# Load phase of the stream step: ScalarE warm-up and per-token sums of squares, and the PSUM placement of the gain transpose

A Trainium2 kernel in raw Bass, reviewed for correctness before it was run.

## The reference

~~~python
import math
import jax, jax.numpy as jnp
from jax import lax
import numpy as np
D_MODEL = 1024
BATCH = 1
SEQ = 1024
DEPTH = 2
DEC_BATCH = 1
DEC_SEQ = 32
PAST_LEN = 512
CHUNK = 64
QBLOCK = 128
N_A = DEPTH // 2
N_B = DEPTH - N_A
H_A = 8
DK_A = D_MODEL // (2 * H_A)
DV_A = D_MODEL // H_A
QK_A = H_A * DK_A
V_A = H_A * DV_A
IN_A = 2 * QK_A + 2 * V_A + 2 * H_A
H_B = 8
HD_B = D_MODEL // (2 * H_B)
K_B = H_B * 2 * HD_B
V_B = H_B * 2 * HD_B
Q_B = H_B * 2 * HD_B
D_FF = 4 * D_MODEL
EPS = 1e-6
NEG_INF = -1e30
kernel_name = 'yoco_mlstm_diffattn_stream_step'
def rmsnorm(x, g):
    xf = x.astype(jnp.float32)
    y = xf * lax.rsqrt(jnp.mean(xf * xf, axis=-1, keepdims=True) + EPS)
    return (y * g.astype(jnp.float32)).astype(x.dtype)
def sqrelu_mlp(x, w_up, w_down):
    return jnp.square(jax.nn.relu(x @ w_up)) @ w_down
def lambda_init(layer_idx):
    return 0.8 - 0.6 * math.exp(-0.3 * layer_idx)
def mlstm_chunk(carry, inp):
    c0, n0, m0 = carry
    q, k, v, li, lf = inp
    seg = q.shape[1]
    fcum = jnp.cumsum(lf, axis=1).transpose(0, 2, 1)
    li_t = li.transpose(0, 2, 1)
    causal = jnp.tril(jnp.ones((seg, seg), dtype=bool))
    dmat = jnp.where(causal, fcum[..., :, None] - fcum[..., None, :] + li_t[..., None, :], NEG_INF)
    a = fcum + m0[..., None]
    m = jnp.maximum(a, jnp.max(dmat, axis=-1))
    s = jnp.einsum('blhd,bshd->bhls', q, k) * jnp.exp(dmat - m[..., None])
    inter = jnp.exp(a - m)
    num = jnp.einsum('bhls,bshe->bhle', s, v) + inter[..., None] * jnp.einsum('blhd,bhde->bhle', q, c0)
    qn = jnp.sum(s, axis=-1) + inter * jnp.einsum('blhd,bhd->bhl', q, n0)
    h = num / jnp.maximum(jnp.abs(qn), jnp.exp(-m))[..., None]
    m_last = m[..., -1]
    w_last = jnp.exp(dmat[..., -1, :] - m_last[..., None])
    decay = jnp.exp(a[..., -1] - m_last)
    c1 = decay[..., None, None] * c0 + jnp.einsum('bhs,bshd,bshe->bhde', w_last, k, v)
    n1 = decay[..., None] * n0 + jnp.einsum('bhs,bshd->bhd', w_last, k)
    return (c1, n1, m_last), h.transpose(0, 2, 1, 3)
def mlstm_mixer(xn, w_in, b_i, b_f, g_h, w_out, state0, seg):
    bsz, seqlen, _ = xn.shape
    proj = xn @ w_in
    q, k, v, o, ig, fg = jnp.split(proj, [QK_A, 2 * QK_A, 2 * QK_A + V_A, 2 * QK_A + 2 * V_A,
                                          2 * QK_A + 2 * V_A + H_A], axis=-1)
    f32 = jnp.float32
    q = q.astype(f32).reshape(bsz, seqlen, H_A, DK_A)
    k = k.astype(f32).reshape(bsz, seqlen, H_A, DK_A) * (DK_A ** -0.5)
    v = v.astype(f32).reshape(bsz, seqlen, H_A, DV_A)
    li = ig.astype(f32) + b_i.astype(f32)
    lf = jax.nn.log_sigmoid(fg.astype(f32) + b_f.astype(f32))
    nc = seqlen // seg
    def to_chunks(t):
        return jnp.moveaxis(t.reshape((bsz, nc, seg) + t.shape[2:]), 1, 0)
    carry0 = (state0[0].astype(f32), state0[1].astype(f32), state0[2].astype(f32))
    state, h = lax.scan(mlstm_chunk, carry0, (to_chunks(q), to_chunks(k), to_chunks(v), to_chunks(li), to_chunks(lf)))
    h = jnp.moveaxis(h, 0, 1).reshape(bsz, seqlen, H_A, DV_A)
    h = rmsnorm(h, g_h.reshape(H_A, DV_A)).reshape(bsz, seqlen, V_A) * jax.nn.sigmoid(o.astype(f32))
    return h.astype(xn.dtype) @ w_out, state
def diff_attn_core(q, k, v, qpos, kpos, lam):
    s = jnp.einsum('bqhcd,bkhcd->bchqk', q.astype(jnp.float32), k.astype(jnp.float32)) * (HD_B ** -0.5)
    allowed = (kpos[None, :] // CHUNK) <= (qpos[:, None] // CHUNK)
    p = jax.nn.softmax(jnp.where(allowed, s, NEG_INF), axis=-1)
    w = p[:, 0] - lam * p[:, 1]
    return jnp.einsum('bhqk,bkhe->bqhe', w, v.astype(jnp.float32))
def diff_attn_mixer(xn, k, v, w_q, lq1, lk1, lq2, lk2, g_sub, w_o, lam_init, qpos, kpos, blocked):
    bsz, seqlen, _ = xn.shape
    f32 = jnp.float32
    q = (xn @ w_q).reshape(bsz, seqlen, H_B, 2, HD_B)
    lam = (jnp.exp(jnp.sum(lq1.astype(f32) * lk1.astype(f32)))
           - jnp.exp(jnp.sum(lq2.astype(f32) * lk2.astype(f32))) + lam_init)
    if blocked:
        nb = seqlen // QBLOCK
        qb = jnp.moveaxis(q.reshape(bsz, nb, QBLOCK, H_B, 2, HD_B), 1, 0)
        pb = qpos.reshape(nb, QBLOCK)
        o = lax.map(lambda blk: diff_attn_core(blk[0], k, v, blk[1], kpos, lam), (qb, pb))
        o = jnp.moveaxis(o, 0, 1).reshape(bsz, seqlen, H_B, 2 * HD_B)
    else:
        o = diff_attn_core(q, k, v, qpos, kpos, lam)
    o = rmsnorm(o, g_sub.reshape(H_B, 2 * HD_B)) * (1.0 - lam_init)
    return o.reshape(bsz, seqlen, V_B).astype(xn.dtype) @ w_o
def run_trunk(x, states0, past_k, past_v, seg, blocked, p):
    bsz, seqlen, _ = x.shape
    past = 0 if past_k is None else past_k.shape[1]
    qpos = past + jnp.arange(seqlen)
    kpos = jnp.arange(past + seqlen)
    c_list, n_list, m_list = [], [], []
    k_new = v_new = k_all = v_all = None
    for l in range(DEPTH):
        h = rmsnorm(x, p['g_mix_pre'][l])
        if l < N_A:
            h, (c1, n1, m1) = mlstm_mixer(h, p['w_in_a'][l], p['b_i_a'][l], p['b_f_a'][l], p['g_h_a'][l],
                                          p['w_out_a'][l], (states0[0][l], states0[1][l], states0[2][l]), seg)
            c_list.append(c1)
            n_list.append(n1)
            m_list.append(m1)
        else:
            if l == N_A:
                kv = rmsnorm(x, p['g_kv']) @ p['w_kv']
                k_new = kv[..., :K_B].reshape(bsz, seqlen, H_B, 2, HD_B)
                v_new = kv[..., K_B:].reshape(bsz, seqlen, H_B, 2 * HD_B)
                if past_k is None:
                    k_all, v_all = k_new, v_new
                else:
                    k_all = jnp.concatenate([past_k.astype(k_new.dtype), k_new], axis=1)
                    v_all = jnp.concatenate([past_v.astype(v_new.dtype), v_new], axis=1)
            j = l - N_A
            h = diff_attn_mixer(h, k_all, v_all, p['w_q_b'][j], p['lambda_q1'][j], p['lambda_k1'][j],
                                p['lambda_q2'][j], p['lambda_k2'][j], p['g_sub_b'][j], p['w_o_b'][j],
                                lambda_init(l), qpos, kpos, blocked)
        x = x + rmsnorm(h, p['g_mix_post'][l])
        f = sqrelu_mlp(rmsnorm(x, p['g_ffn_pre'][l]), p['w_up'][l], p['w_down'][l])
        x = x + rmsnorm(f, p['g_ffn_post'][l])
    return x, (jnp.stack(c_list), jnp.stack(n_list), jnp.stack(m_list)), k_new, v_new
def setup_inputs(seed: int = 0) -> dict:
    key = jax.random.key(seed)
    ks = jax.random.split(key, 32)
    def nrm(k, shape, scale):
        return jax.random.normal(k, shape, jnp.float32) * scale
    return {
        'x_prompt': nrm(ks[0], (BATCH, SEQ, D_MODEL), 1.0),
        'x_sample': nrm(ks[1], (DEC_BATCH, DEC_SEQ, D_MODEL), 1.0),
        'cache_k': nrm(ks[2], (DEC_BATCH, PAST_LEN, H_B, 2, HD_B), 1.0),
        'cache_v': nrm(ks[3], (DEC_BATCH, PAST_LEN, H_B, 2 * HD_B), 1.0),
        'state_c': nrm(ks[4], (N_A, DEC_BATCH, H_A, DK_A, DV_A), 0.5),
        'state_n': nrm(ks[5], (N_A, DEC_BATCH, H_A, DK_A), 0.5),
        'state_m': nrm(ks[6], (N_A, DEC_BATCH, H_A), 1.0),
        'w_in_a': nrm(ks[7], (N_A, D_MODEL, IN_A), D_MODEL ** -0.5),
        'b_i_a': nrm(ks[8], (N_A, H_A), 0.1),
        'b_f_a': 3.0 + nrm(ks[9], (N_A, H_A), 0.5),
        'g_h_a': 1.0 + nrm(ks[10], (N_A, V_A), 0.02),
        'w_out_a': nrm(ks[11], (N_A, V_A, D_MODEL), V_A ** -0.5),
        'g_kv': 1.0 + nrm(ks[12], (D_MODEL,), 0.02),
        'w_kv': nrm(ks[13], (D_MODEL, K_B + V_B), D_MODEL ** -0.5),
        'w_q_b': nrm(ks[14], (N_B, D_MODEL, Q_B), D_MODEL ** -0.5),
        'lambda_q1': nrm(ks[15], (N_B, HD_B), 0.1),
        'lambda_k1': nrm(ks[16], (N_B, HD_B), 0.1),
        'lambda_q2': nrm(ks[17], (N_B, HD_B), 0.1),
        'lambda_k2': nrm(ks[18], (N_B, HD_B), 0.1),
        'g_sub_b': 1.0 + nrm(ks[19], (N_B, V_B), 0.02),
        'w_o_b': nrm(ks[20], (N_B, V_B, D_MODEL), V_B ** -0.5),
        'g_mix_pre': 1.0 + nrm(ks[21], (DEPTH, D_MODEL), 0.02),
        'g_mix_post': 1.0 + nrm(ks[22], (DEPTH, D_MODEL), 0.02),
        'g_ffn_pre': 1.0 + nrm(ks[23], (DEPTH, D_MODEL), 0.02),
        'g_ffn_post': 1.0 + nrm(ks[24], (DEPTH, D_MODEL), 0.02),
        'w_up': nrm(ks[25], (DEPTH, D_MODEL, D_FF), D_MODEL ** -0.5),
        'w_down': nrm(ks[26], (DEPTH, D_FF, D_MODEL), D_FF ** -0.5),
    }
def reference(x_prompt, x_sample, cache_k, cache_v, state_c, state_n, state_m,
              w_in_a, b_i_a, b_f_a, g_h_a, w_out_a, g_kv, w_kv, w_q_b,
              lambda_q1, lambda_k1, lambda_q2, lambda_k2, g_sub_b, w_o_b,
              g_mix_pre, g_mix_post, g_ffn_pre, g_ffn_post, w_up, w_down):
    p = {'w_in_a': w_in_a, 'b_i_a': b_i_a, 'b_f_a': b_f_a, 'g_h_a': g_h_a, 'w_out_a': w_out_a,
         'g_kv': g_kv, 'w_kv': w_kv, 'w_q_b': w_q_b, 'lambda_q1': lambda_q1, 'lambda_k1': lambda_k1,
         'lambda_q2': lambda_q2, 'lambda_k2': lambda_k2, 'g_sub_b': g_sub_b, 'w_o_b': w_o_b,
         'g_mix_pre': g_mix_pre, 'g_mix_post': g_mix_post, 'g_ffn_pre': g_ffn_pre,
         'g_ffn_post': g_ffn_post, 'w_up': w_up, 'w_down': w_down}
    bsz = x_prompt.shape[0]
    zero_state = (jnp.zeros((N_A, bsz, H_A, DK_A, DV_A), jnp.float32),
                  jnp.zeros((N_A, bsz, H_A, DK_A), jnp.float32),
                  jnp.zeros((N_A, bsz, H_A), jnp.float32))
    y_prompt, (c_p, n_p, m_p), k_p, v_p = run_trunk(x_prompt, zero_state, None, None, CHUNK, True, p)
    y_sample, (c_s, n_s, m_s), k_s, v_s = run_trunk(x_sample, (state_c, state_n, state_m), cache_k, cache_v,
                                                    x_sample.shape[1], False, p)
    return (y_prompt, y_sample, c_p, n_p, m_p, k_p, v_p, c_s, n_s, m_s, k_s, v_s)
_drawn_inputs = setup_inputs
def setup_inputs(seed=0):
    import zlib
    import numpy as np
    out = dict(_drawn_inputs(seed))
    spreads = {}
    factors = {'g_h_a': 3.607,
     'g_kv': 2.857,
     'lambda_k2': 3.9,
     'g_sub_b': 5.544,
     'g_mix_post': 2.903,
     'g_ffn_pre': 3.21,
     'g_ffn_post': 3.373}
    for name, (base, spread) in spreads.items():
        noise = np.random.default_rng([zlib.crc32(name.encode()), seed]).standard_normal(out[name].shape)
        drawn = base * np.exp(spread * noise) if base else spread * noise
        out[name] = __import__('jax').numpy.asarray(drawn.astype(out[name].dtype))
    for name, factor in factors.items():
        out[name] = (out[name] * factor).astype(out[name].dtype)
    return out
~~~

## The kernel before

This version failed with a data race:

~~~text
RaceCondition: Single-core race (core 0)
WRITE(SQ) without proper synchronization with prior op WRITE(SQ) which is Activation instruction #1, but this WRITE is only synchronized with Activation instructions through #0.
Prior Instruction I-10683 : ACT Activation wait:S[phase]>=4 out=[dt.float32@SQ_set:[[1056, 128], [1, 1]]] in=[dt.float32@ones_set:[[1, 128], [1, 1]], 0, 1, 0] func=ActivationFunctionType.Square 
Current Instruction I-10685 : ACT Activation wait:S[x_in0]>=16 out=[dt.float32@SQ_set:[[1056, 128], [1, 1024]], dt.float32@TV_set:[[27, 128], [1, 1]]] in=[dt.float32@Y_set:[[8448, 128], [1, 1024]], 0, 1, 0] func=ActivationFunctionType.Square  update:S[x_sumsq]++1
~~~

Parts that the change does not touch are left out, as marked.

~~~python
from contextlib import ExitStack
import math
import concourse.bass as bass
from concourse import mybir
F32 = mybir.dt.float32
F32R = mybir.dt.float32r
ALU = mybir.AluOpType
ACT = mybir.ActivationFunctionType
AX = mybir.AxisListType.X
P = 128
D = 1024
KB = D // P
SEQ, DEC = 1024, 32
T = SEQ + DEC
NG = 3
G = T // NG
PAST = 512
H = 8
DK, DV = 64, 128
LC = 128
NT = SEQ // P
NCH = NT + 1
NPAIR = H // 2
DFF = 4 * D
FFG = DFF // 512
EPS = 1e-6
NEG = -1e30
LAM_INIT = 0.8 - 0.6 * math.exp(-0.3)
ATT_SCALE = 64 ** -0.5
K_SCALE = DK ** -0.5
SCOL = SEQ + PAST
NKEY = SCOL + DEC
U_PROJ, N_PROJ = 0, 24
U_OUT = U_PROJ + N_PROJ
U_MLP0 = U_OUT + KB
U_KV, N_KV = U_MLP0 + 8 * FFG, 16
U_Q = U_KV + N_KV
U_WO = U_Q + KB
U_MLP1 = U_WO + KB
G_PROJ = 0
G_OUT = G_PROJ + NG * N_PROJ
G_MLP0 = G_OUT + NG * KB
G_KV = G_MLP0 + 36 * FFG
G_Q = G_KV + NG * N_KV
G_WO = G_Q + NG * KB
G_MLP1 = G_WO + NG * KB
RING = 6
GAINS = ["mix_pre0", "mix_pre1", "mix_post0", "mix_post1", "ffn_pre0", "ffn_pre1", "ffn_post0", "ffn_post1",
         "kv", "h", "sub"]
R_U, R_INTER, R_G, R_EM, R_LI, R_LF, R_M, R_FC = range(8)
def stream_step(nc, x_prompt, x_sample, cache_k, cache_v, state_c, state_n, state_m, w_in, b_i, b_f, g_h, w_out,
# ... lines 52 to 54 left out
    with ExitStack() as ctx:
        def sb(name, shape, dt=F32, scope=ctx):
            return scope.enter_context(nc.sbuf_tensor(name, shape, dt))
        sems = {}
        def sem(name):
            if name not in sems:
                sems[name] = ctx.enter_context(nc.semaphore(name))
            return sems[name]
        X = sb("X", [P, KB, T])
        XH = sb("XH", [P, KB, T], F32R)
        XL = sb("XL", [P, KB, T], F32R)
        WR = sb("WR", [P, 2, D])
        WH = sb("WH", [P, 2, D], F32R)
        WL = sb("WL", [P, 2, D], F32R)
        RB = sb("RB", [P, T])
        STG = sb("STG", [P, 2, T])
        SQ = sb("SQ", [P, T])
        TV = sb("TV", [P, 3, NCH])
        ident = sb("ident", [P, P])
        ones = sb("ones", [P, 1])
        GN = sb("GN", [P, len(GAINS) * KB])
        lam = sb("lam", [P, 8])
        half = sb("half", [P, NCH])
        mean_eps = sb("mean_eps", [P, 2])
        bg = sb("bg", [H, 4])
        MP = sb("MP", [H, NCH])
        with ExitStack() as sc:
            KK = sb("KK", [P, 2, NKEY], F32, sc)
            VV = sb("VV", [P, 2, 13, P], F32, sc)
            QQ = sb("QQ", [P, 2, T], F32, sc)
            CK = sb("CK", [P, 4, P], F32, sc)
            with ExitStack() as under:
                OT = sb("OT", [P, 2, NCH, P], F32, under)
            P0 = sb("P0", [P, 3, D], F32, sc)
            P1 = sb("P1", [P, 2, D], F32, sc)
            TT = sb("TT", [P, 2, KB, P], F32, sc)
            OC = sb("OC", [P, 2, NCH, P], F32, sc)
            SQS = sb("SQS", [P, NCH, P], F32, sc)
            AS = sb("AS", [P, 6, 4], F32, sc)
            SM = sb("SM", [P, 2, 2, NCH], F32, sc)
            HS = sb("HS", [P, 4, NCH], F32, sc)
            MA = sb("MA", [P, P], F32, sc)
            MB = sb("MB", [P, P], F32, sc)
        OTS, OTL = SQ[:, :], STG[:, 0, :]
        Y = sb("Y", [P, KB, T])
        rows = Y
        XT = Y[:, :, :].rearrange("p k t -> p (k t)")[:, 0:NT * D].rearrange("p (j n) -> p j n", j=NT)
        with ExitStack() as sc:
            with ExitStack() as under:
                OUTB = sb("OUTB", [P, 4, D], F32, under)
            HH = sb("HH", [P, 4, T], F32R, sc)
            HL = sb("HL", [P, 4, T], F32R, sc)
            with ExitStack() as under:
                OUTA = sb("OUTA", [P, 3, D], F32, under)
            with ExitStack() as under:
                STG2 = sb("STG2", [P, 2, T], F32, under)
            MT = sb("MT", [P, 2, G], F32, sc)
            M2 = sb("M2", [P, 2, G], F32, sc)
        with ExitStack() as sc:
            WG = sb("WG", [P, KB, 16], F32, sc)
            WGH = sb("WGH", [P, KB, 40], F32R, sc)
            WGL = sb("WGL", [P, KB, 40], F32R, sc)
            RST = sb("RST", [H, T], F32, sc)
            gain_rows = sb("gain_rows", [len(GAINS) * KB, P], F32, sc)
            lam_in = sb("lam_in", [P, 4, DK], F32, sc)
            XS = sb("XS", [DEC, D], F32, sc)
        with ExitStack() as sc:
            CH = sb("CH", [P, 2, 16, LC], F32, sc)
            RC = sb("RC", [H, 2, LC], F32, sc)
            KN = sb("KN", [P, 4 * P], F32, sc)
            VC = sb("VC", [P, H, DV + 1], F32, sc)
            DT = sb("DT", [P, H, LC], F32, sc)
            SD = sb("SD", [P, H, LC], F32, sc)
            QI = sb("QI", [P, NPAIR, LC], F32, sc)
            CB = sb("CB", [P, NPAIR, DV + 1], F32, sc)
            CS = sb("CS", [P, NPAIR, DV + 1], F32, sc)
            HN = sb("HN", [P, H, DV], F32, sc)
            MS = sb("MS", [P, 2, 8, H], F32, sc)
            DEC4 = sb("DEC4", [P, NPAIR], F32, sc)
            mask = sb("mask", [P, LC], F32, sc)
        SN = SQ[:, 0:H * DV].rearrange("p (h e) -> p h e", h=H)
        with ExitStack() as sc:
            OG = sb("OG", [P, 4, T], F32, sc)
        PS = ctx.enter_context(nc.psum_tensor("PS", [P, 8, 512], F32))
        def gcol(name, k):
            j = GAINS.index(name) * KB
            return GN[:, j + k:j + k + 1] if isinstance(k, int) else GN[:, bass.ds(k + j, 1)]
        def grp(g):
            return slice(g * G, (g + 1) * G)
# ... lines 144 to 169 left out
        PHASES = ["load"]
# ... lines 171 to 184 left out
        TPT = 2 * (NT + 1)
# ... lines 186 to 223 left out
        FILL = (2, 3, 4, 5, 6, 7)
        TAKE = (4, 6, 8)
        OUT_ROUND = (6, 7, 8)
        ATT_SET = 8
        PH = {n: i + 1 for i, n in enumerate(PHASES)}
        SPLITS = {n: i for i, n in enumerate(["n0", "h", "n2", "wo"])}
        BOUNDS = {n: i for i, n in enumerate(["b0", "b1", "b2", "b3"])}
        MLP_BOUND = ("b1", "b3")
        STATS = {"b0": ("y0", "y1", "x0", "y2", "x1", "x2"), "b1": ("y0", "y1", "y2", "x0", "x1", "x2"),
                 "b3": ("y0", "y1", "y2")}
        STATS["b2"] = STATS["b0"]
        UNITS_AT = {"b0": 3, "b1": 4, "b2": 3}
# ... lines 236 to 267 left out
        def _(sp):
# ... lines 269 to 275 left out
            for j, (w, r) in enumerate([(g_mix_pre, 0), (g_mix_post, 16), (g_ffn_pre, 32), (g_ffn_post, 48)]):
                sp.dma_start(gain_rows[r:r + 16, :], w.rearrange("l (k p) -> (l k) p", p=P)).then_inc(gains_in, 16)
            sp.dma_start(gain_rows[64:72, :], g_kv.rearrange("(k p) -> k p", p=P)).then_inc(gains_in, 16)
            sp.dma_start(gain_rows[72:80, :], g_h.rearrange("l (k p) -> (l k) p", p=P)).then_inc(gains_in, 16)
            sp.dma_start(gain_rows[80:88, :], g_sub.rearrange("l (k p) -> (l k) p", p=P)).then_inc(gains_in, 16)
            sp.dma_start(WR[:, 1, :].rearrange("p (k n) -> p k n", k=KB), weight_cols(w_in2, 1)).then_inc(sem("w_in1"), 16)
            for j, v in enumerate([b_i, b_f, state_m[0]]):
# ... lines 283 to 341 left out
        def _(pe):
# ... lines 343 to 377 left out
            def sums(name, what, total, count):
                pe.wait_ge(sem(total), count)
                for c, t0, L in pieces(int(what[1])):
                    mm = pe.matmul(PS[0:L, 7, c:c + 1], SQ[:, t0:t0 + L], ones[:, :], start=True, stop=True)
                mm.then_inc(sem("tok_sum"), 1)
            def spread(name, what):
# ... lines 384 to 386 left out
                for p, (c, t0, L) in enumerate(pieces(int(what[1]))):
                    mm = pe.matmul(PS[:, 6, p * P:p * P + L], TV[0:L, 2, c:c + 1].to_broadcast([L, P]), ident[0:L, 0:L],
                                   start=True, stop=True)
                mm.then_inc(sem("tok_spread"), 1)
            def y_sums(name, g):
                it = Items(name)
                sums(name, f"y{g}", "yq_add", it.whole(g))
            def x_sums(name, g):
                sums(name, f"x{g}", "xq_add", 21 * BOUNDS[name] + 7 * g + 7)
            def along(name, half_item):
                for n, g in ((20, 0), (36, 1)):
                    if half_item == n:
                        y_sums(name, g)
                    if half_item == n + 2:
                        spread(name, f"y{g}")
                if name in ("b0", "b2"):
                    if half_item == 44:
                        x_sums(name, 0)
                    if half_item == 46:
                        spread(name, "x0")
            def spread_first():
                pe.wait_ge(sem("n0_pow"), 1)
                for t in range(NCH):
                    L = P if t < NT else DEC
                    if t == NT:
                        pe.wait_ge(sem("rb"), 1)
                    mm = pe.matmul(PS[:, 6 + t // 4 % 2, (t % 4) * P:(t % 4) * P + L],
                                   TV[0:L, 2, t:t + 1].to_broadcast([L, P]), ident[0:L, 0:L], start=True, stop=True)
                    if t % 4 == 3 or t == NT:
                        mm.then_inc(sem("n0_spread"), 1)
            barrier(pe, PH["load"])
            pe.wait_ge(sem("ident"), 2)
            for t in range(NCH):
                L = P if t < NT else DEC
                src = XT[:, t, :] if t < NT else XS[:, :]
                pe.wait_ge(sem(f"x_in{t}"), 16)
                if t >= 4:
                    pe.wait_ge(sem("x_cp"), t - 3)
                for b in range(KB):
                    mm = pe.transpose(PS[:, 2 * (t % 4) + b // 4, (b % 4) * L:(b % 4 + 1) * L], src[:, b * P:b * P + P],
                                      ident[0:L, 0:L])
                mm.then_inc(sem("x_turned"), 1)
            pe.wait_ge(sem("gains_in"), 16 * 7)
            pe.transpose(PS[:, 0, 256:344], gain_rows[:, :], ident[0:88, 0:88]).then_inc(sem("gains_turned"), 1)
            pe.wait_ge(sem("wg_lo"), 1)
            pe.wait_ge(w_lo, 1)
            pe.wait_ge(sem("x_cp"), NCH)
            pe.wait_ge(sem("gains"), 1)
            for k in range(KB):
                pe.wait_ge(sem("x_lo"), KB * SPLITS["n0"] + k + 1)
                ws = slice(k * P, k * P + P)
                for g in range(NG):
                    mm = three(PS[0:40, 5 - g, 0:G], WGH[:, k, :], WGL[:, k, :], XH[:, k, grp(g)], XL[:, k, grp(g)],
                               k == 0, k == KB - 1)
                    if k == KB - 1:
                        mm.then_inc(sem("gates_mm"), 1)
                for g in range(NG):
                    mm = three(PS[:, g, 0:G], WH[:, 0, ws], WL[:, 0, ws], XH[:, k, grp(g)], XL[:, k, grp(g)],
                               k == 0, k == KB - 1)
                    if k == KB - 1:
                        mm.then_inc(mm_done, 1)
                if k == 4:
                    spread_first()
            pe.wait_ge(sem("gates_read"), 6)
            unit(1, 2, 3)
            dense(U_PROJ, G_PROJ, 16)
            unit(0, FILL0, 3 * (FILL0 - 1))
            def turn_in(C):
                pe.wait_ge(sem(f"ch_in{C.par}"), 16 * C.half + 16)
                pe.wait_ge(sem("rc_in"), 16 * C.n + 16)
                pe.wait_ge(sem("c_hn"), 4 * C.n + 4)
                pe.wait_ge(sem("c_qn"), 4 * C.n + 4)
                pe.wait_ge(sem("c_y"), C.n + 1)
                for b in range(4):
                    pe.transpose(PS[C.f, 6, b * P:b * P + P], CH[:, C.par, 4 + b, C.f], ident[:, :])
                for b in range(H):
                    pe.transpose(PS[C.f, b // 4, (b % 4) * P:(b % 4) * P + P], CH[:, C.par, 8 + b, C.f], ident[:, :])
                pe.transpose(PS[C.f, 2, 496:496 + H], RC[:, 0, C.f], ident[0:H, 0:H])
                pe.transpose(PS[C.f, 2, 496 + H:512], RC[:, 1, C.f], ident[0:H, 0:H]).then_inc(sem("c_turned"), 1)
            def scores(C):
                pe.wait_ge(sem("c_upd"), 4 * C.n + 4)
                for h in range(H):
                    r = slice(64 * (h % 2), 64 * (h % 2) + 64)
                    mm = pe.matmul(PS[C.f, 3 + h % 2, (h // 2) * C.L:(h // 2 + 1) * C.L], CH[r, C.par, 4 + h // 2, C.f],
                                   CH[r, C.par, h // 2, C.f], start=True, stop=True)
                mm.then_inc(sem("c_scores"), 1)
            def numerator(C):
# ... lines 474 to 478 left out
                S = C.state
# ... lines 480 to 499 left out
            def turn_out(C, last=False):
# ... lines 501 to 506 left out
                for h in range(H):
                    mm = pe.transpose(PS[:, 5 + h // 4, (h % 4) * C.L:(h % 4 + 1) * C.L], HN[C.f, h, :], ident[C.f, C.f])
                mm.then_inc(sem("c_hT"), 1)
            def fill(C, g):
# ... lines 511 to 646 left out
            def row_op(q):
# ... lines 648 to 650 left out
                if r == 2:
                    mm = pe.transpose(PS[0:DEC, 6 + q % 2, 0:P], kv_stage(v)[:, SEQ:T], ident[:, :])
                else:
                    for t in range(4):
                        c = (4 * r + t) * P
                        mm = pe.transpose(PS[:, 6 + q % 2, t * P:t * P + P], kv_stage(v)[:, c:c + P], ident[:, :])
                mm.then_inc(sem("kv_turned"), 1)
            def rows_behind(n):
# ... lines 659 to 708 left out
            def att_turn(t):
# ... lines 710 to 713 left out
                for b, K in t.blocks:
                    mm = pe.transpose(PS[0:K, 4 + b // 4, (b % 4) * t.L:(b % 4 + 1) * t.L],
                                      P0[t.f, t.third, b * P:b * P + K], ident[t.f, t.f])
                mm.then_inc(sem("a_turned"), 1)
            def att_values(t, first):
# ... lines 719 to 729 left out
            def att_out(h, hp, r, taken):
# ... lines 731 to 735 left out
                for j in range(4 * r, min(4 * r + 4, NCH)):
                    L = P if j < NT else DEC
                    c = (j % 4) * P
                    mm = pe.transpose(PS[:, 6, c:c + L], OC[0:L, hp, j, :], ident[0:L, 0:L])
                mm.then_inc(sem("a_oT"), 1)
            def att_fill(q, t):
# ... lines 742 to 756 left out
            def att_cache(q, t):
                pe.wait_ge(sem("ck_in"), 32 * q + (16 * t.hp + 16))
                pe.wait_ge(bank_free, 6 * q + (RING + G_Q + 3 * (t.hp + 1)))
                for b in range(4):
                    mm = pe.transpose(PS[:, 7, b * P:b * P + P], CK[:, b, :], ident[:, :])
                mm.then_inc(sem("a_ckT"), 1)
            def att_turn_of_loop(q, first=False, last=False):
# ... lines 764 to 792 left out
            def out_rows(t):
                L = P if t < NT else DEC
# ... lines 795 to 801 left out
                for b in range(KB):
                    mm = pe.transpose(PS[0:L, 2 * (t % 3) + b // 4, (b % 4) * P:(b % 4) * P + P],
                                      X[:, b, t * P:t * P + L], ident[:, :])
                mm.then_inc(sem("y_turned"), 1)
            for t in range(2):
# ... lines 807 to 813 left out
        def _(act):
            mm_done, bank_free, w_hi = sem("mm_done"), sem("bank_free"), sem("w_hi")
            def split_hi(s, u2, g):
                act.wait_ge(sem(f"w_in{s}"), 16 * u2 + 16)
                if g is not None:
                    act.wait_ge(mm_done, g)
                act.activation(WH[:, s, :], WR[:, s, :], ACT.Copy).then_inc(w_hi, 1)
            def split_spare(e, u2, g, mlp):
                act.wait_ge(sem(f"w_in{e % 2}"), 16 * u2 + 16)
                act.wait_ge(mm_done, g)
                act.activation(spare(e, mlp)[0], raw_in(e % 2), ACT.Copy).then_inc(w_hi, 1)
            def take_first():
                for b, c in enumerate((slice(0, 512), slice(512, SEQ), slice(SEQ, T))):
                    act.wait_ge(sem("n0_spread"), b + 1)
                    act.activation(RB[:, c], PS[:, 6 + b % 2, 0:c.stop - c.start], ACT.Copy).then_inc(sem("rb"), 1)
            def take_rms(name, what):
                act.wait_ge(sem("tok_spread"), stat(name, what) + 1)
                act.activation(RB[:, grp(int(what[1]))], PS[:, 6, 0:G], ACT.Copy).then_inc(sem("rb"), 1)
            def square(it, i, freed):
                o, g = it.order[i]
                ps = PS[:, i % 6, 0:G]
                if it.mlp:
                    act.wait_ge(bank_free, freed + i + 1)
                else:
                    act.wait_ge(mm_done, freed - RING + i + 1)
                if it.reuse(i) is not None:
                    act.wait_ge(sem("yq_add"), it.reuse(i))
                act.activation(SQ[:, grp(g)] if o == 0 else STG[:, o % 2, grp(g)], Y[:, o, grp(g)] if it.mlp else ps,
                               ACT.Square).then_inc(sem("squared"), 1)
                if not it.mlp:
                    act.activation(Y[:, o, grp(g)], ps, ACT.Copy).then_inc(bank_free, 1)
            def x_step(name, j, pre):
                b, g, k = BOUNDS[name], j // KB, j % KB
                act.wait_ge(sem("x_new"), 24 * b + j + 1)
                act.activation(XH[:, k, grp(g)], X[:, k, grp(g)], ACT.Copy, scale=gcol(pre, k)).then_inc(sem("bx_hi"), 1)
                if k >= 3:
                    act.wait_ge(sem("xq_add"), 21 * b + 7 * g + k - 2)
                act.activation(SQ[:, grp(g)] if k == 0 else STG[:, k % 2, grp(g)], X[:, k, grp(g)], ACT.Square)\
                    .then_inc(sem("squared_x"), 1)
            def last_pass(name, pre, freed, u0, done):
                it = Items(name)
                for i in range(it.first, 24):
                    square(it, i, freed)
                    for n, what in ((10, "y0"), (18, "y1"), (22, "x0")):
                        if i == it.at(n) and (not it.mlp or what != "x0"):
                            take_rms(name, what)
                    for j in it.steps(i) if pre else ():
                        x_step(name, j, pre)
                    if pre and i == it.at(18):
                        split_hi(0, u0 // 2, done[0])
                    if pre and i == it.at(20):
                        split_hi(1, u0 // 2, done[1])
                for j in it.rest() if pre else ():
                    if j == (8 if it.mlp else 15):
                        split_spare(0 if it.mlp else 2, u0 // 2 + 1, 0, False)
                    if j == 10 and it.mlp:
                        split_spare(1, u0 // 2 + 1, 0, False)
                    for n, what in ((10, "y2"), (13, "x0"), (20, "x1")) if it.mlp else ((16, "y2"), (21, "x1")):
                        if j == n:
                            take_rms(name, what)
                    x_step(name, j, pre)
            barrier(act, PH["load"])
            act.activation(SQ[:, 0:1], ones[:, :], ACT.Square)
            def weights_hi():
                split_hi(0, 0, None)
                act.wait_ge(sem("wg_in"), 16)
                act.wait_ge(sem("wg_zero"), 2)
                act.activation(WGH[:, :, 0:8], WG[:, :, 0:8], ACT.Copy).then_inc(sem("wg_hi"), 1)
                act.activation(WGH[:, :, 32:40], WG[:, :, 8:16], ACT.Copy).then_inc(sem("wg_hi"), 1)
            for t in range(NCH):
                L = P if t < NT else DEC
                act.wait_ge(sem(f"x_in{t}"), 16)
                act.activation(SQ[0:L, 0:D], XT[:, t, :] if t < NT else XS[:, :], ACT.Square,
                               accum_out=TV[0:L, 0, t:t + 1]).then_inc(sem("x_sumsq"), 1)
            weights_hi()
            act.wait_ge(sem("gains_turned"), 1)
            act.activation(GN[:, :], PS[:, 0, 256:344], ACT.Copy).then_inc(sem("gains"), 1)
            act.wait_ge(sem("gains"), 1)
            act.wait_ge(sem("x_cp"), NCH)
            for k in range(KB):
                act.activation(XH[:, k, :], X[:, k, :], ACT.Copy, scale=gcol("mix_pre0", k)).then_inc(sem("x_hi"), 1)
            take_first()
            def store(s, dst, src, name="stg"):
                act.dma_start(dst, src).then_inc(sem(f"{name}{s}"), 16)
            def stored_unit(i, s, n3, dst):
                act.wait_ge(bank_free, n3 + (RING + 3))
                store(s, dst, STG[:, s, :])
                split_hi(s, i + 1, n3 + 3)
            split_hi(1, 0, None)
            stored_unit(0, 0, 0, proj_s[0])
            m_, tmp = rows[0:H, R_M, :], rows[0:H, R_EM, :]
            act.wait_ge(sem("g_abs"), 1)
            act.activation(tmp, tmp, ACT.Exp, scale=-1.0).then_inc(sem("g_exp"), 1)
            act.wait_ge(sem("g_one"), 1)
            act.activation(tmp, tmp, ACT.Ln).then_inc(sem("g_exp"), 1)
            stored_unit(0, 1, 3, proj_s[1])
            act.wait_ge(sem("g_m"), 1)
            act.activation(tmp, m_, ACT.Exp, scale=-1.0).then_inc(sem("g_fin"), 1)
            act.wait_ge(sem("g_inter"), 1)
            act.activation(rows[0:H, R_INTER, :], rows[0:H, R_INTER, :], ACT.Exp).then_inc(sem("g_fin"), 1)
            act.wait_ge(sem("g_fin"), 2)
            act.dma_start(gate_s.rearrange("r h t -> h r t"), rows[0:H, 0:2, :]).then_inc(sem("gate_st"), 16)
            act.dma_start(m_prompt[0].rearrange("b h -> h b"), rows[0:H, R_M, SEQ - 1:SEQ]).then_inc(sem("m_st"), 16)
            act.dma_start(m_sample[0].rearrange("b h -> h b"), rows[0:H, R_M, T - 1:T]).then_inc(sem("m_st"), 16)
            act.wait_ge(sem("cs_zero"), 1)
            sc_, sn_ = state_c[0, 0], state_n[0, 0]
            for a in range(2):
                r = slice(64 * a, 64 * a + 64)
                act.dma_start(CS[r, :, 0:DV], sc_.rearrange("(q a) d e -> a d q e", a=2)[a]).then_inc(sem("cs_in"), 16)
                with nc.allow_non_contiguous_dma(reason="one normaliser column"):
                    act.dma_start(CS[r, :, DV:DV + 1], sn_.rearrange("(q a) (d o) -> a d q o", a=2, o=1)[a])\
                        .then_inc(sem("cs_in"), 16)
            with act.Fori(1, 8) as i:
                for s in range(2):
                    stored_unit(i, s, 6 * i + 3 * s, proj_s[2 * i + s])
            def load_qkv(C):
                act.dma_start(CH[:, C.par, :, C.f], proj_s[0:16, :, C.cols].rearrange("b p t -> p b t"))\
                    .then_inc(sem(f"ch_in{C.par}"), 16)
            def load_exponents(C):
# ... lines 933 to 950 left out
            def chunk_in(C):
                act.wait_ge(sem("c_turned"), C.n + 1)
                act.activation(KN[C.f, :], PS[C.f, 6, :], ACT.Copy, scale=K_SCALE).then_inc(sem("c_kn"), 1)
                act.activation(VC[C.f, 0:4, 0:DV], PS[C.f, 0, :].rearrange("p (h e) -> p h e", h=4), ACT.Copy)\
                    .then_inc(sem("c_vc"), 1)
                act.wait_ge(sem("c_cols"), C.n + 1)
# ... lines 957 to 960 left out
            def chunk_out(C):
                act.wait_ge(sem("c_num"), C.n + 1)
                act.wait_ge(sem("c_hT"), C.n + 1)
                for a in range(2):
                    act.activation(HN[C.f, a:6:2, :], PS[C.f, a, 0:3 * (DV + 1)].rearrange("p (h e) -> p h e", h=3)[:, :, 0:DV],
                                   ACT.Copy).then_inc(sem("c_hn"), 1)
                for a in range(2):
                    act.activation(HN[C.f, 6 + a, :], PS[C.f, 2 + 3 * a, 0:DV], ACT.Copy).then_inc(sem("c_hn"), 1)
                for a in range(2):
                    act.activation(C.number(2)[:, a:6:2], PS[C.f, a, DV:3 * (DV + 1):DV + 1], ACT.Copy)\
                        .then_inc(sem("c_qn"), 1)
                for a in range(2):
                    act.activation(C.number(2)[:, 6 + a:7 + a], PS[C.f, 2 + 3 * a, DV:DV + 1], ACT.Copy).then_inc(sem("c_qn"), 1)
                act.wait_ge(sem("c_hn"), 4 * C.n + 8)
                act.activation(SN[C.f, :, :], HN[C.f, :, :], ACT.Square).then_inc(sem("c_sn"), 1)
            def step(C, N, N2, filled):
                chunk_out(C)
# ... lines 978 to 1012 left out
            for k in range(KB):
                if k + 2 < KB:
                    gate(k + 2)
                act.wait_ge(sem("h_gated"), k + 1)
                act.activation(XH[:, k, :], Y[:, k, :], ACT.Copy).then_inc(sem("x_hi"), 1)
                if k < 4:
                    load_o(k + 4)
# ... lines 1020 to 1035 left out
            def mlp(l, u0, g0):
                def half(j, n, m, g):
                    act.wait_ge(bank_free, RING + 36 * j + (g0 + n + 1))
                    act.activation(HH[:, m, grp(g)], MT[:, n % 2, :], ACT.Square).then_inc(sem("h_hi"), 1)
                def up(j, first=False):
                    if first:
# ... lines 1042 to 1069 left out
            def row_op(q):
# ... lines 1071 to 1075 left out
                if r == 2:
                    act.activation(OT[0:DEC, v % 2, NT, :], ps[0:DEC, 0:P], ACT.Copy).then_inc(sem("kv_rows"), 1)
                    act.wait_ge(sem("kv_rows"), q + 1)
                    dp, ds_, h = (kp, ks, v) if v < H else (vp, vs, v - H)
                    store(v % 2, dp[h], OT[:, v % 2, 0:NT, :], "kv_st")
                    store(v % 2, ds_[h], OT[0:DEC, v % 2, NT, :], "kv_st")
                else:
                    act.activation(OT[:, v % 2, 4 * r:4 * r + 4, :], ps.rearrange("p (t c) -> p t c", t=4), ACT.Copy)\
                        .then_inc(sem("kv_rows"), 1)
            def keys_out(n):
                act.wait_ge(bank_free, RING + G_KV + (9 + n if n < 4 else 3 * n + 3))
                store(n % 4, kT_s[n], kv_stage(n), "kt_st")
            def queries_in(k):
                act.wait_ge(sem("kv_last"), k + 1) if k < KB - 1 else act.wait_ge(mm_done, G_KV + 3 * N_KV)
                act.activation(XH[:, k, :], X[:, k, :], ACT.Copy, scale=gcol("mix_pre1", k)).then_inc(sem("x_hi"), 1)
            def load_k(h, s):
                act.dma_start(KK[:, s, 0:SEQ], kT_s[h][:, 0:SEQ]).then_inc(sem(f"k_in{s}"), 16)
# ... lines 1093 to 1133 left out
            for a in range(2):
                act.activation(lam[:, 2 + a:3 + a], lam[:, a:a + 1], ACT.Exp).then_inc(sem("lam_exp"), 1)
            def att_extras(q, t, first, last):
                h, more = t.h, not (last and t.hp == 1)
                if t.i == 0:
                    act.wait_ge(sem("a_ckT"), h + 1)
                    act.activation(KK[:, t.hp, SEQ:SCOL], PS[:, 7, :], ACT.Copy).then_inc(sem("kc_in"), 1)
                    split_hi(t.hp, q + (U_Q // 2 + 1), 6 * q + (G_Q + 3 * (t.hp + 1)))
                if t.i == 2 and more:
# ... lines 1143 to 1150 left out
                if not more:
                    if 1 <= t.i < H - 1:
                        k = t.i - 1
                        act.wait_ge(sem(f"o_in{k % 2}"), 16 * (k // 2 + 1))
                        act.activation(XH[:, k, :], STG[:, k % 2, :], ACT.Copy, scale=gcol("sub", k))\
                            .then_inc(sem("x_hi"), 1)
                    if t.i < H - 2:
# ... lines 1158 to 1162 left out
            def att_square(h, hp):
                act.wait_ge(sem("a_oc"), 9 * h + 9)
                act.wait_ge(sem("a_ss"), h)
                act.activation(SQS[:, :, :], OC[:, hp, :, :], ACT.Square).then_inc(sem("a_sq"), 1)
            def att_exp(t, m, first):
                act.wait_ge(sem("a_max"), 2 * t.n + (m + 1))
# ... lines 1169 to 1174 left out
            def att_out(h, r, dst):
                act.wait_ge(sem("a_oT"), 3 * h + (r + 1))
                c = slice(512 * r, min(512 * r + 512, T))
                act.activation(dst[:, c], PS[:, 6, 0:c.stop - c.start], ACT.Copy).then_inc(sem("a_otc"), 1)
            def att_turned(t, first):
                act.wait_ge(sem("a_turned"), t.n + 1)
                if not (first and t.n < 2):
                    act.wait_ge(sem("a_out"), t.n - 1)
                for src, dst in t.turned():
                    ins = act.activation(dst, src, ACT.Copy)
                ins.then_inc(sem("a_t"), 1)
            act.wait_ge(sem("att_set"), ATT_SET)
# ... lines 1187 to 1207 left out
            act.wait_ge(sem("a_otc"), 3 * (H - 1))
            act.activation(XH[:, KB - 2, :], OTS, ACT.Copy, scale=gcol("sub", KB - 2)).then_inc(sem("x_hi"), 1)
            att_square(H - 1, 1)
            act.wait_ge(sem("x_lo"), KB * SPLITS["wo"] + KB - 2)
            for r in range(3):
                att_out(H - 1, r, OTL)
            act.wait_ge(sem("a_otc"), 3 * H)
            act.activation(XH[:, KB - 1, :], OTL, ACT.Copy, scale=gcol("sub", KB - 1)).then_inc(sem("x_hi"), 1)
            out_dense("b2", G_WO, U_WO, "ffn_pre1", U_MLP1, G_MLP1)
            mlp(1, U_MLP1, G_MLP1)
            def out_rows(t):
                act.wait_ge(sem("y_turned"), t + 1)
                for b in range(2 if t < 5 else 1):
                    act.activation(y_half(t, b), PS[0:P if t < NT else DEC, 2 * (t % 3) + b, :], ACT.Copy)\
                        .then_inc(sem("y_out_a"), 1)
            for t in range(2):
# ... lines 1224 to 1228 left out
        def _(dve):
# ... lines 1230 to 1261 left out
            def add_square(it, i):
                o, g = it.order[i]
                if o:
                    dve.wait_ge(sem("squared"), 24 * it.b + i + 1)
                    dve.wait_ge(sem("yq_add"), it.adds(i) - 1)
                    dve.tensor_tensor(SQ[:, grp(g)], SQ[:, grp(g)], STG[:, o % 2, grp(g)], ALU.add)\
                        .then_inc(sem("yq_add"), 1)
            def add_x(it, j):
                g, k = j // KB, j % KB
                if k:
                    dve.wait_ge(sem("squared_x"), 24 * it.b + j + 1)
                    dve.wait_ge(sem("xq_add"), 21 * it.b + 7 * g + k - 1)
                    dve.tensor_tensor(SQ[:, grp(g)], SQ[:, grp(g)], STG[:, k % 2, grp(g)], ALU.add)\
                        .then_inc(sem("xq_add"), 1)
            def first_take(n):
# ... lines 1277 to 1333 left out
            dve.memset(mean_eps[:, 1:2], EPS)
            dve.memset(ones[:, :], 1.0 / D)
            dve.sem_inc(bank_free, RING)
            barrier(dve, PH["load"])
# ... lines 1338 to 1344 left out
            for t in range(NCH):
# ... lines 1346 to 1348 left out
                dve.tensor_copy(X[:, :, c].rearrange("p (a b) t -> p a b t", a=2),
                                PS[:, b:b + 2, 0:4 * L].rearrange("p a (b t) -> p a b t", b=4)).then_inc(sem("x_cp"), 1)
            weights_lo()
            dve.wait_ge(sem("x_cp"), NCH)
            dve.wait_ge(sem("gains"), 1)
            x_lo(0, "mix_pre0", "n0")
            dve.wait_ge(sem("x_sumsq"), NCH)
            dve.tensor_scalar(TV[:, 1, :], TV[:, 0, :], 1.0 / D, EPS, ALU.mult, ALU.add).then_inc(sem("n0_var"), 1)
            for k in range(1, KB):
                x_lo(k, "mix_pre0", "n0")
            dve.tensor_scalar(GN[:, 80:88], GN[:, 80:88], 1.0 - LAM_INIT, None, ALU.mult)
            link = [0]
            def ln(ins):
                link[0] += 1
                ins.then_inc(sem("lam"), 1)
                dve.wait_ge(sem("lam"), link[0])
            dve.wait_ge(sem("consts"), 16 * 7)
            ln(dve.tensor_tensor(lam_in[:, 0, :], lam_in[:, 0, :], lam_in[:, 1, :], ALU.mult))
            ln(dve.tensor_tensor(lam_in[:, 2, :], lam_in[:, 2, :], lam_in[:, 3, :], ALU.mult))
            ln(dve.reduce_sum(lam[:, 0:1], lam_in[:, 0, :], AX))
            ln(dve.reduce_sum(lam[:, 1:2], lam_in[:, 2, :], AX))
            dve.wait_ge(sem("rst"), 1)
            dve.wait_ge(sem("rb"), 3)
# ... lines 1372 to 1465 left out
            def update(C):
                S = C.state
# ... lines 1468 to 1520 left out
            C = Chunk(NT // 2, 0)
# ... lines 1522 to 1619 left out
            dve.wait_ge(sem("lam_exp"), 2)
            ln(dve.tensor_tensor(lam[:, 4:5], lam[:, 3:4], lam[:, 2:3], ALU.subtract))
            ln(dve.tensor_scalar(lam[:, 5:6], lam[:, 4:5], LAM_INIT, None, ALU.subtract))
            def take_q(g, n, s, bank):
                dve.wait_ge(mm_done, n)
# ... lines 1625 to 1699 left out
        def _(pool):
            def token_pow(name, what):
# ... lines 1702 to 1704 left out
                pool.tensor_tensor(TV[:, 2, c], TV[:, 1, c], half[:, 0:3], ALU.pow).then_inc(sem("tok_pow"), 1)
            pool.memset(ident[:, :], 0.0).then_inc(sem("ident"), 1)
            pool.wait_ge(sem("ident"), 1)
            pool.affine_select(out=ident[:, :], in_=ident[:, :], compare_op=ALU.not_equal, fill=1.0, base=0,
                               pattern=[[-1, P]], channel_multiplier=1).then_inc(sem("ident"), 1)
            pool.memset(WGH[:, :, :].bitcast(F32), 0.0).then_inc(sem("wg_zero"), 1)
            pool.memset(WGL[:, :, :].bitcast(F32), 0.0).then_inc(sem("wg_zero"), 1)
# ... lines 1712 to 1773 left out
_INS = ['x_prompt', 'x_sample', 'cache_k', 'cache_v', 'state_c', 'state_n', 'state_m', 'w_in_a', 'b_i_a', 'b_f_a',
        'g_h_a', 'w_out_a', 'g_kv', 'w_kv', 'w_q_b', 'lambda_q1', 'lambda_k1', 'lambda_q2', 'lambda_k2', 'g_sub_b',
        'w_o_b', 'g_mix_pre', 'g_mix_post', 'g_ffn_pre', 'g_ffn_post', 'w_up', 'w_down']
_OUTS = [(1, SEQ, D), (1, DEC, D), (1, 1, H, DK, DV), (1, 1, H, DK), (1, 1, H), (1, SEQ, H, 2, 64), (1, SEQ, H, 128),
         (1, 1, H, DK, DV), (1, 1, H, DK), (1, 1, H), (1, DEC, H, 2, 64), (1, DEC, H, 128)]
def kernel(**inputs):
# ... lines 1780 to 1785 left out
    for name in _INS:
        a = _np.ascontiguousarray(inputs[name])
        arrays[f"in_{name}"] = a
        args.append(nc.dram_tensor(f"in_{name}", a.shape, _mybir.dt.from_np(a.dtype), kind="ExternalInput").ap())
    for i, shape in enumerate(_OUTS):
        args.append(nc.dram_tensor(f"out_{i}", shape, _mybir.dt.float32, kind="ExternalOutput").ap())
    for name, n in (("proj_s", 24), ("kT_s", H), ("o_s", H)):
        args.append(nc.dram_tensor(name, (n, P, T), _mybir.dt.float32).ap())
    args.append(nc.dram_tensor("gate_s", (2, H, T), _mybir.dt.float32).ap())
# ... lines 1795 to 1798 left out
~~~

## The change

The load phase turns nine token tiles through PSUM on TensorE while ScalarE accumulates each token's sum of squares into `TV`. The change sends the ScalarE warm-up result to a spare column of `lam` and makes each later sum of squares wait for the previous one before it reuses the scratch in `SQ`. It also moves the transpose of the packed gain rows to bank 2, behind the copy that empties that bank, so that it no longer shares bank 0 with the last token tile.

~~~diff
--- before.py
+++ after.py
@@ -426,9 +426,10 @@
                     mm = pe.transpose(PS[:, 2 * (t % 4) + b // 4, (b % 4) * L:(b % 4 + 1) * L], src[:, b * P:b * P + P],
                                       ident[0:L, 0:L])
                 mm.then_inc(sem("x_turned"), 1)
             pe.wait_ge(sem("gains_in"), 16 * 7)
-            pe.transpose(PS[:, 0, 256:344], gain_rows[:, :], ident[0:88, 0:88]).then_inc(sem("gains_turned"), 1)
+            pe.wait_ge(sem("x_cp"), 6)
+            pe.transpose(PS[:, 2, 0:88], gain_rows[:, :], ident[0:88, 0:88]).then_inc(sem("gains_turned"), 1)
             pe.wait_ge(sem("wg_lo"), 1)
             pe.wait_ge(w_lo, 1)
             pe.wait_ge(sem("x_cp"), NCH)
             pe.wait_ge(sem("gains"), 1)
@@ -872,9 +873,9 @@
                         if j == n:
                             take_rms(name, what)
                     x_step(name, j, pre)
             barrier(act, PH["load"])
-            act.activation(SQ[:, 0:1], ones[:, :], ACT.Square)
+            act.activation(lam[:, 6:7], ones[:, :], ACT.Square)
             def weights_hi():
                 split_hi(0, 0, None)
                 act.wait_ge(sem("wg_in"), 16)
                 act.wait_ge(sem("wg_zero"), 2)
@@ -882,13 +883,15 @@
                 act.activation(WGH[:, :, 32:40], WG[:, :, 8:16], ACT.Copy).then_inc(sem("wg_hi"), 1)
             for t in range(NCH):
                 L = P if t < NT else DEC
                 act.wait_ge(sem(f"x_in{t}"), 16)
+                if t:
+                    act.wait_ge(sem("x_sumsq"), t)
                 act.activation(SQ[0:L, 0:D], XT[:, t, :] if t < NT else XS[:, :], ACT.Square,
                                accum_out=TV[0:L, 0, t:t + 1]).then_inc(sem("x_sumsq"), 1)
             weights_hi()
             act.wait_ge(sem("gains_turned"), 1)
-            act.activation(GN[:, :], PS[:, 0, 256:344], ACT.Copy).then_inc(sem("gains"), 1)
+            act.activation(GN[:, :], PS[:, 2, 0:88], ACT.Copy).then_inc(sem("gains"), 1)
             act.wait_ge(sem("gains"), 1)
             act.wait_ge(sem("x_cp"), NCH)
             for k in range(KB):
                 act.activation(XH[:, k, :], X[:, k, :], ACT.Copy, scale=gcol("mix_pre0", k)).then_inc(sem("x_hi"), 1)
~~~

## The check

The check is the build for the chip, then a run in the instruction-level simulator with its race detector on. The run must end, and the outputs must be finite and agree with the reference within bounds. The ways it can end:

A. it passes
B. a data race: two accesses to the same memory (SBUF, PSUM or DRAM) that nothing orders, a PSUM bank conflict among them
C. a semaphore race: a wait that different increments can meet, or an increment or clear that is not ordered with a wait and can change what the wait sees
D. deadlock or hang: instructions wait on each other for ever, whether the build finds the cycle, the simulator stops, or the run times out
E. NaN or inf turns up in an output or on the way
F. wrong values: finite, but they differ from the reference by more than the check allows
G. a read of memory that was never written or still holds another tile's data, or an access out of bounds
H. the build refuses the kernel: no space, an operand or instruction that the hardware rules do not allow, or a check of the builder such as low-precision accumulation
I. the chip stops the program with an error

## The review, before the run

**The `SQ` scratch.** The reported pair was the warm-up write to `SQ[:, 0:1]` followed by tile 0's write to `SQ[0:L, 0:D]`, both on ScalarE with nothing between them. The warm-up now writes `lam[:, 6:7]`, so tile 0 is the first writer of `SQ`.

For t = 1..8, `act.wait_ge(sem("x_sumsq"), t)` waits for exactly the t increments made by tiles 0..t-1. The wait cannot block for ever, because each increment comes from an earlier instruction of the same queue. Tile 8 makes the ninth increment, which matches DVE's `wait_ge(sem("x_sumsq"), NCH)`. The next visible ScalarE write to these bytes is `SN`. It comes after waits on later ScalarE completions, such as `gains` and `c_hn`.

**The `lam` column.** `lam` has 8 columns, and the visible code uses 0 to 5. Column 6 is never read in the lines shown, and no other visible write covers it. The `ones` input is written before the load barrier.

**PSUM bank 2.** Tile t uses banks `2*(t%4)` and the next one, so bank 2 belongs to tiles 1 and 5. Tile 5's copy is the sixth `x_cp` increment, so `pe.wait_ge(sem("x_cp"), 6)` means DVE has left banks 2 and 3. It also orders the new write after tile 5's own transposes.

Tiles 6, 7 and 8 use banks 4/5, 6/7 and 0/1. DVE copies still in flight therefore touch neither the PE write nor the ScalarE read of bank 2. In the old place, bank 0 columns 256:344, the gain transpose could meet DVE's copy of tile 8 in the same bank. The Trainium skill's PSUM page counts disjoint columns of one bank and quadrant as a collision, so this move was needed.

**Reuse of bank 2.** The first projection group writes `PS[:, 2, 0:G]`. PE first waits for `gains`, which the ScalarE read of `PS[:, 2, 0:88]` increments, and for `x_cp` = 9. Gate groups use banks 5, 4 and 3, and those are free by then.

**Shapes.** `gain_rows` is [88, 128] and the transpose gives [128, 88]. The destination columns 0:88 and the `GN` width of 88 agree. Seven gain DMAs increment by 16 and the wait is 16*7.

**Cycles.** The new PE wait needs only DVE's first six copies, and those need only tiles already turned. DVE reaches `weights_lo` after all nine copies. ScalarE runs `weights_hi` before waiting for `gains_turned`, so `wg_lo` and `w_lo` do not depend on the gain transpose. No cycle appears.

**First spread.** Tokens 0–3 go to bank 6, 4–7 to bank 7, and tile 8 back to bank 6 after `rb` >= 1. `take_first` reads bank 6, 7, 6 behind `n0_spread` 1, 2, 3. PE reaches this at k == 4 and needs `n0_pow`. The chain back is Pool, then DVE's `n0_var`, then `x_sumsq` = 9. ScalarE's `x_hi` loop needs nothing from PE beyond the gains, so it reaches `take_first`.

**Aliasing of `Y`.** `XT` and `rows` share `Y`. DVE has waited for `x_cp` = 9 (PE reads done) and `x_sumsq` = 9 (ScalarE reads done) before the visible gate work.

**Numerics.** The gain values and the squared sums are unchanged; only location and ordering differ.

**Least trusted place.** `dve.tensor_scalar(TV[:, 1, :], TV[:, 0, :], ...)` reads all 128 partitions of column 8, while ScalarE fills only `TV[0:32, 0, 8]`. Rows 32–127 need an initial memset, which would sit in the omitted DVE setup beside the `mean_eps` and `ones` memsets. PE later uses only `TV[0:L, 2, t]`, so any finite fill is harmless.

The second concern is that the earlier run stopped at nearly the first ScalarE instruction. Later phases of this version, including the aliased scratch regions, have therefore not been exercised by that run. Nothing visible there is broken.

Chances: A 0.64, B 0.16, C 0.03, D 0.04, E 0.03, F 0.04, G 0.04, H 0.01, I 0.01.

Forecast: A.

## The result

The version passed the check. It also gave the right result on a Trainium2 chip.

## Why

**Warm-up against tile 0.** The earlier run decides this place. The detector named two ScalarE writes of `SQ`: the `Square` of `ones`, and the `Square` of `Y_set` that follows a wait on `x_in0`. It said the second was synchronised with Activation instructions only through #0, while the first was #1. Sharing one engine's queue was therefore not enough.

The warm-up now writes `lam[:, 6:7]`. The visible code uses `lam` columns 0 to 5 only, so the column meets no other visible access. Tile 0 is then the first load-phase writer of `SQ` in the visible code.

**Tile t-1 against tile t.** All nine trips write `SQ[0:L, 0:D]`. Before the change each trip waited only for its own `x_in` DMA, so the same kind of pair was open between every two trips. The earlier run stopped before it could report one.

Now trip t ≥ 1 waits `sem("x_sumsq")` ≥ t. Trips 0 to t-1 give exactly t increments, all from earlier instructions of the same queue, so the wait is both sufficient and satisfiable. Waiting for t-1 would leave the previous trip open. Waiting for t+1 would make trip t wait for its own increment and hang. Neither slip was run.

**Gain transpose in bank 2.** Tile t is turned into banks `2 * (t % 4)` and the next, so tile 5 fills banks 2 and 3. Tile 8's own wait, `t - 3`, guarantees only `x_cp` ≥ 5, that is, tiles 0 to 4 copied. Without the new `pe.wait_ge(sem("x_cp"), 6)`, or with 5 in it, DVE could still be copying tile 5 out of bank 2 while PE wrote the gains there. With 6, bank 2 is drained, and tiles 6, 7 and 8 lie in banks 4 to 7, 0 and 1.

The old place was bank 0, columns 256:344. Tile 8 puts 4 × 32 = 128 columns into each of banks 0 and 1, so the columns were disjoint but the bank was the same. Nothing visible held the gain write behind DVE's copy of tile 8. The Trainium skill's PSUM page says disjoint columns of one bank and quadrant still collide. No run above reported that pair.

**Bank 2 afterwards.** ScalarE reads `PS[:, 2, 0:88]` behind `gains_turned` and then increments `gains`. PE waits for `gains` and for `x_cp` = `NCH` before the projection's g = 2 group writes `PS[:, g, 0:G]`. Moving the producer without its reader would have filled `GN` with other data; both lines moved together, and both widths are 88.

**No cycle.** In PE's code the wait for six copies stands after all nine tile transposes, and those six copies belong to tiles already turned. ScalarE runs `weights_hi()` before it waits for `gains_turned`, so the first weight split does not hang on the gains.

**Not settled.** The passing run does not say which edits were necessary beyond the warm-up one, since no version with a single edit was run. DVE reads all partitions of `TV[:, 0, :]`, while column 8 receives 32 rows from ScalarE. The check counts a read of never-written memory as a failure, so the pass points to an earlier fill of the other rows; the printed code does not show it. PE uses only `TV[0:L, 2, t]`. Later phases rest on the result, because much of their code is left out.

## On a chip

The Trainium skill's PSUM page says that when two engines meet in one PSUM bank and quadrant the hardware neither arbitrates nor stalls, and that colliding reads can return wrong data. The chip run reported above gave the right result, which supports the ordering read from the code but does not cover every timing.

## The review in hindsight

The forecast was right. The deciding step was the count "Tile 5's copy is the sixth `x_cp` increment", together with the count that trip t of the `SQ` loop waits for exactly t earlier increments. Following bank 2 on to the first projection closed the remaining path.

One sentence claims more than was known: "so this move was needed". The skill page makes the old, unordered bank 0 placement a collision hazard, but a wait for all nine copies would also have ordered it in place, and the earlier run stopped on `SQ` without reporting it. The review also left out the number that shows why the new wait matters: tile 8's wait guarantees only `x_cp` ≥ 5, one short of what bank 2 requires.

The place called least trusted, the rows of `TV` column 8 that ScalarE does not fill, did no harm. Since a read of never-written memory would fail the check, the pass points to a fill in the omitted lines, which the printed code does not confirm.

## What to carry to other kernels

When a race report names two writes on the same engine, look for every other pair of the same shape, such as successive loop trips that reuse one scratch buffer, and check that each is ordered by a counted semaphore wait or an explicit drain, or moved to separate memory. When a PSUM result moves to another bank, find the last tile that used that bank, count which increment marks its evacuation, and compare that with what earlier waits already guarantee. Judge PSUM collisions between engines by bank and quadrant, not by columns.
